# A change to a kernel

A Trainium2 kernel in Tile. Each change is traced through the code before it is run; then its result is given, and at the end why.

## The inputs

From the reference program:

~~~python
D_MODEL = 1024
BATCH = 1
SEQ = 1024
DEPTH = 2
CTX_LEN = 256
GRID_W = 64
EPS = 1e-6
N_MOD = 6
HEAD_DIM = 64
ATTN_WIDTH = D_MODEL // 2
N_HEADS = ATTN_WIDTH // HEAD_DIM
N_KV_HEADS = 2
Q_PER_KV = N_HEADS // N_KV_HEADS
ROPE_THETA = 10000.0
ATTN_BLOCK = 128
SSD_WIDTH = D_MODEL - ATTN_WIDTH
SSD_HEAD_DIM = 64
SSD_HEADS = SSD_WIDTH // SSD_HEAD_DIM
SSD_GROUPS = 2
HEADS_PER_GROUP = SSD_HEADS // SSD_GROUPS
D_STATE = 128
CONV_WIDTH = 5
SSD_CHUNK = 128
D_FF = -(-8 * D_MODEL // (3 * 256)) * 256
Q_DIM = N_HEADS * HEAD_DIM
KV_DIM = N_KV_HEADS * HEAD_DIM
BC_DIM = SSD_GROUPS * D_STATE
XBC_DIM = SSD_WIDTH + 2 * BC_DIM
IN_DIM = Q_DIM + 2 * KV_DIM + SSD_WIDTH + XBC_DIM + SSD_HEADS
IN_SPLITS = (Q_DIM, Q_DIM + KV_DIM, Q_DIM + 2 * KV_DIM, Q_DIM + 2 * KV_DIM + SSD_WIDTH,
             Q_DIM + 2 * KV_DIM + SSD_WIDTH + XBC_DIM)
kernel_name = 'hybrid_attn_ssd_dit_trunk'
_drawn_inputs = setup_inputs
def setup_inputs(seed: int = 0) -> dict:
    key = jax.random.key(seed)
    ks = jax.random.split(key, 24)
    f32 = jnp.float32
    L = DEPTH
    def nrm(k, shape, scale):
        return jax.random.normal(k, shape, f32) * scale
    def gain(k, shape):
        return 1.0 + 0.05 * jax.random.normal(k, shape, f32)
    dt0 = jnp.exp(jax.random.uniform(ks[14], (L, 2, SSD_HEADS), f32, math.log(1e-3), math.log(1e-1)))
    dt_bias = dt0 + jnp.log(-jnp.expm1(-dt0))
    a_log = jnp.log(jax.random.uniform(ks[15], (L, 2, SSD_HEADS), f32, 1.0, 16.0))
    nk = jax.random.split(ks[6], 4)
    return {
        'x': nrm(ks[0], (BATCH, SEQ, D_MODEL), 1.0),
        'c': nrm(ks[1], (BATCH, D_MODEL), 1.0),
        'ctx': nrm(ks[2], (BATCH, CTX_LEN, D_MODEL), 1.0),
        'c_ctx': nrm(ks[3], (D_MODEL,), 1.0),
        'w_mod': nrm(ks[4], (L, D_MODEL, N_MOD * D_MODEL), 0.5 * D_MODEL ** -0.5),
        'b_mod': nrm(ks[5], (L, N_MOD * D_MODEL), 0.02),
        'norm_mix_pre': gain(nk[0], (L, D_MODEL)),
        'norm_mix_post': gain(nk[1], (L, D_MODEL)),
        'norm_ffn_pre': gain(nk[2], (L, D_MODEL)),
        'norm_ffn_post': gain(nk[3], (L, D_MODEL)),
        'w_in': nrm(ks[10], (L, D_MODEL, IN_DIM), D_MODEL ** -0.5),
        'q_norm': gain(ks[11], (L, HEAD_DIM)),
        'k_norm': gain(ks[12], (L, HEAD_DIM)),
        'conv_w': nrm(ks[13], (L, CONV_WIDTH, XBC_DIM), CONV_WIDTH ** -0.5),
        'conv_b': nrm(ks[16], (L, XBC_DIM), 0.02),
        'dt_bias_fwd': dt_bias[:, 0],
        'dt_bias_bwd': dt_bias[:, 1],
        'a_log_fwd': a_log[:, 0],
        'a_log_bwd': a_log[:, 1],
        'd_skip': 1.0 + 0.1 * jax.random.normal(ks[17], (L, SSD_HEADS), f32),
        'ssd_norm': gain(ks[18], (L, SSD_WIDTH)),
        'w_out': nrm(ks[19], (L, D_MODEL, D_MODEL), D_MODEL ** -0.5),
        'w_gate': nrm(ks[20], (L, D_MODEL, D_FF), D_MODEL ** -0.5),
        'w_up': nrm(ks[21], (L, D_MODEL, D_FF), D_MODEL ** -0.5),
        'w_down': nrm(ks[22], (L, D_FF, D_MODEL), D_FF ** -0.5),
    }
def setup_inputs(seed=0):
    import zlib
    import numpy as np
    out = dict(_drawn_inputs(seed))
    spreads = {}
    factors = {'ctx': 5.034,
     'norm_ffn_post': 2.768,
     'q_norm': 8.0,
     'k_norm': 8.0,
     'conv_b': 5.386,
     'd_skip': 3.893,
     'ssd_norm': 2.801}
    for name, (base, spread) in spreads.items():
        noise = np.random.default_rng([zlib.crc32(name.encode()), seed]).standard_normal(out[name].shape)
        drawn = base * np.exp(spread * noise) if base else spread * noise
        out[name] = jnp.asarray(drawn.astype(out[name].dtype))
    for name, factor in factors.items():
        out[name] = (out[name] * factor).astype(out[name].dtype)
    return out
~~~

## The kernel

This version passes the check below. Parts that the changes do not touch are left out, as marked.

~~~python
import itertools
from contextlib import ExitStack
import numpy as np
import concourse.bass as bass
import concourse.bacc as bacc
import concourse.tile as tile
from concourse import mybir
F32 = mybir.dt.float32
F32R = mybir.dt.float32r
AF = mybir.ActivationFunctionType
ALU = mybir.AluOpType
AX = mybir.AxisListType
PSUM = bass.MemoryType.PSUM
DRAM = bass.MemoryType.DRAM
P = 128
D = 1024
KT = D // P
CTX = 256
LAT = 1024
TOK = CTX + LAT
NT = TOK // P
NCT = CTX // P
DEPTH = 2
NH = 8
HD = 64
DFF = 2816
NFF = DFF // P
EPS = 1e-6
ROWW = CTX + LAT + 6
XW = D
# ... lines 31 to 47 left out
class Trunk:
    def __init__(self, nc, tc, es, I, out):
        self.nc, self.tc, self.es, self.I, self.out = nc, tc, es, I, out
        pool = lambda name, **kw: es.enter_context(tc.tile_pool(name=name, reuse_waits="tile", **kw))
# ... lines 52 to 58 left out
        self.psm = es.enter_context(tc.tile_pool(name="psm", bufs=1, space=PSUM, reuse_waits="tile"))
        self.grp = pool("grow", bufs=1)
        self.dr = es.enter_context(tc.tile_pool(name="dr", bufs=1, space=DRAM))
        c = self.cst.tile([P, 6 * P + 2 * NT], F32, name="cst_all")
# ... lines 63 to 65 left out
        self.pick = self.cst.tile([64, 2 * NT], F32R, name="pick")
        nc.vector.tensor_copy(self.pick, c[0:64, 6 * P:6 * P + 2 * NT])
        ir = self.cst.tile([P, P], F32R, name="ident_r")
        nc.vector.tensor_copy(ir, self.ident)
        self.ident_r = ir
        self.junk = self.cst.tile([P, 512], F32, name="junk")
        self.mhalf = self.cst.tile([P, 16], F32, name="mhalf")
        nc.gpsimd.memset(self.mhalf, -0.5)
        d = lambda name, shape: self.dr.tile(shape, F32, name=name)
        self.mod_d = [d(f"mod{l}", [2, 6 * D]) for l in range(DEPTH)]
        self.x_d = [d(f"xs{i}", [TOK, D]) for i in range(2 * DEPTH)]
# ... lines 77 to 79 left out
        self.k_d = [d(f"k{l}", [P, 2, TOK]) for l in range(DEPTH)]
        self.v_d = [d(f"v{l}", [NT, P, 256]) for l in range(DEPTH)]
        self.ea_d = [d(f"ea{l}", [2, NT, 8, P]) for l in range(DEPTH)]
        self.h_d = [d(f"hs{l}", [NT, P, 2, 512]) for l in range(DEPTH)]
        self.mix_d = [d(f"mix{l}", [NT, P, 1024]) for l in range(DEPTH)]
        self.cols = {}
    def psw(self):
        return self.psm.tile([P, 512], F32, tag="w", bufs=5, name="ps_w")
    def pss(self):
        return self.psm.tile([P, 512], F32, tag="s", bufs=3, name="ps_s")
    def x(self, dt=F32, n=D):
        t = self.xp.tile([P, XW], F32, tag="x", name="xt")
        return t[:, :n] if dt is F32 else t[:, :n].bitcast(dt)
    def s2(self, dt=F32, n=512):
        t = self.s2p.tile([P, 512], F32, tag="s2", name="s2t")
        return t[:, :n] if dt is F32 else t[:, :n].bitcast(dt)
    def split(self, hi, lo, src, eng=None):
        self.nc.scalar.copy(hi, src)
        (eng or self.nc.vector).tensor_tensor(lo, src, hi.bitcast(F32), op=ALU.subtract)
    RING = 5
    def unit(self, parts, shape, dst=None, eng=None):
        nc = self.nc
        n = int(np.prod(shape))
        r = self.raw.tile([P, 1024], F32, tag="raw", name="raw_t")
        rv = r[:, :n].rearrange("p (a b) -> p a b", a=shape[0])
        for sl, ap in parts:
            nc.sync.dma_start(rv[:, :, sl], ap)
        w = dst if dst is not None else self.wr.tile([P, 2, 1024], F32R, tag="w", name="w_t")
        self.split(w[:, 0, :n], w[:, 1, :n], r[:, :n], eng)
        return w[:, :, :n].rearrange("p s (a b) -> p s a b", a=shape[0])
    def plan(self):
        I = self.I
        seq = []
        kp = lambda w, a, b: w[:, a:b].rearrange("(k p) n -> p k n", p=P)
        def chunk(l, name, c0, n, extra=None):
            w = I["w_in"][l]
            for i in range(KT // 2):
                rows = w[i * 2 * P:(i + 1) * 2 * P]
                parts = [(slice(0, n), kp(rows, c0, c0 + n))]
                m = n
                if extra:
                    parts.append((slice(n, n + extra[1]), kp(rows, extra[0], extra[0] + extra[1])))
                    m = n + extra[1]
                seq.append(((l, name, i), parts, (2, m)))
        for l in range(DEPTH):
            for ct in range(8):
                c0 = 1280 + ct * P
                seq.append(((l, "xbc", ct), [(slice(0, P), kp(I["w_in"][l], c0, c0 + P))], (KT, P)))
            chunk(l, "kv", 512, 256, (2304, 8))
            chunk(l, "q", 0, 512)
            chunk(l, "z", 768, 512)
            for kt in range(self.RING):
                seq.append(((l, "o", kt), [(slice(0, 1024), I["w_out"][l][kt * P:(kt + 1) * P, :].unsqueeze(1))], (1, 1024)))
            for grp in range(2 if l == 0 else 1):
                order = [("g", 0), ("u", 0), ("d", 0)]
                for ff in range(1, NFF):
                    order += [("g", ff), ("u", ff), ("d", ff)]
                for kind, ff in order:
                    if kind == "d":
                        seq.append(((l, kind, grp, ff), [(slice(0, 1024), I["w_down"][l][ff * P:(ff + 1) * P, :].unsqueeze(1))], (1, 1024)))
                    else:
                        w = I["w_gate" if kind == "g" else "w_up"][l]
                        seq.append(((l, kind, grp, ff), [(slice(0, P), kp(w, ff * P, (ff + 1) * P))], (KT, P)))
        self.seq, self.nemit, self.freed, self.U = seq, 0, set(), {}
    def pump(self):
        while self.nemit < len(self.seq):
            i = self.nemit
            if i >= self.RING and self.seq[i - self.RING][0] not in self.freed:
                return
            key, parts, shape = self.seq[i]
            self.U[key] = self.unit(parts, shape, None, None if key[1] in "zo" else self.nc.gpsimd)
            self.nemit += 1
    def free(self, *key):
        self.freed.add(key)
        del self.U[key]
        self.pump()
    def mm3(self, out, st, mv, first, last):
        mm = self.nc.tensor.matmul
        mm(out, st[0], mv[0], start=first, stop=False)
        mm(out, st[0], mv[1], start=False, stop=False)
        mm(out, st[1], mv[0], start=False, stop=last)
    def rstd(self, ss, n, w=1):
        nc = self.nc
        r = self.sm.tile([P, 16], F32, tag="rstd", name="rstd_t")[:, :w]
        nc.gpsimd.tensor_scalar(r, ss, 1.0 / n, EPS, op0=ALU.mult, op1=ALU.add)
        nc.gpsimd.tensor_tensor(r, r, self.mhalf[:, :w], op=ALU.pow)
        return r
    def row_rstd(self, parts, n):
        nc = self.nc
        ss = self.sm.tile([P, 4], F32, tag="ss", name="ss_t")
        for i, a in enumerate(parts):
            nc.scalar.activation(self.junk[:, :a.shape[-1]], a, AF.Square, accum_out=ss[:, i:i + 1])
        if len(parts) == 2:
            nc.gpsimd.tensor_tensor(ss[:, 2:3], ss[:, 0:1], ss[:, 1:2], op=ALU.add)
            return self.rstd(ss[:, 2:3], n)
        return self.rstd(ss[:, 0:1], n)
    def silu_c(self):
        nc = self.nc
        ps = self.psw
        c16 = self.cst.tile([16, P], F32, name="c16")
        nc.sync.dma_start(c16[0:8], self.I["c"].rearrange("o (k p) -> (o k) p", p=P))
        nc.sync.dma_start(c16[8:16], self.I["c_ctx"].rearrange("(k p) -> k p", p=P))
        nc.scalar.activation(c16, c16, AF.Silu)
        t = ps()
        nc.tensor.transpose(t[:, 0:16], c16, self.ident[:16, :16])
        self.cT = self.cst.tile([P, KT, 32], F32, name="cT")
        nc.vector.memset(self.cT, 0.0)
        nc.vector.tensor_copy(self.cT[:, :, 0:2], t[:, 0:16].rearrange("p (v k) -> p k v", v=2))
    def mod_section(self, l, sec, tiles, ps):
        nc = self.nc
        acc = ps()
        for kt in range(KT):
            r = tiles(kt)
            for j in range(4):
                nc.tensor.matmul(acc[32 * j:32 * j + 32, 0:256], self.cT[:, kt, :], r[:, j * 256:(j + 1) * 256], start=kt == 0,
                                 stop=kt == KT - 1, tile_position=(0, 32 * j))
            if kt < KT - 1:
                yield
        bm = self.s2(n=256)
        nc.gpsimd.memset(bm, 0.0)
        for j in range(4):
            c0 = sec * D + j * 256
            nc.sync.dma_start(bm[32 * j:32 * j + 2], self.I["b_mod"][l:l + 1, c0:c0 + 256].broadcast_to([2, 256]))
        nc.vector.tensor_tensor(bm, bm, acc[:, 0:256], op=ALU.add)
        for j in range(4):
            nc.sync.dma_start(self.mod_d[l][:, sec * D + j * 256:sec * D + (j + 1) * 256], bm[32 * j:32 * j + 2])
        yield
    def mod_src(self, l, sec, kt):
        return self.I["w_mod"][l, kt * P:(kt + 1) * P, sec * D:(sec + 1) * D]
    def mod_stream(self, l, secs, ps):
        for sec in secs:
            def tiles(kt):
                r = self.raw.tile([P, 1024], F32, tag="raw", name="raw_m")
                self.nc.sync.dma_start(r, self.mod_src(l, sec, kt))
                return r
            yield from self.mod_section(l, sec, tiles, ps)
    def mod_first(self):
        st = {}
        for sec, tag in ((0, "hb"), (1, "ha")):
            st[sec] = self.big.tile([P, KT, 1024], F32, tag=tag, name="mod_st")
            for kt in range(KT):
                self.nc.sync.dma_start(st[sec][:, kt], self.mod_src(0, sec, kt))
        for sec in range(2):
            for _ in self.mod_section(0, sec, lambda kt: st[sec][:, kt], self.psw):
                pass
    def mod_cols(self, l, which):
        nc = self.nc
        ps = self.psw
        s0 = 3 * which
        rows = self.s2(n=P)
# ... lines 230 to 237 left out
        cc = self.cst.tile([P, 40], F32, name=f"cols{l}{which}")
# ... lines 239 to 243 left out
    def pre_scale(self, xs):
        for a in xs:
            r = self.row_rstd([a[:, 0:512], a[:, 512:1024]], D)
            self.nc.gpsimd.tensor_scalar(a, a, r, 1.0, op0=ALU.mult, op1=ALU.mult)
    def pre_flip(self, xs, span, i, l, which):
        nc = self.nc
        ps = self.psw
        cc = self.cols[l, which]
        n = len(xs) * P
# ... lines 253 to 255 left out
        dst = self.hT[nm]
        for k2 in range(0, KT, 2):
            t = ps()
            h = self.s2()
            for k in range(2):
                kt = k2 + k
                for j, a in enumerate(xs):
                    nc.tensor.transpose(t[:, k * n + j * P:k * n + (j + 1) * P], a[:, kt * P:(kt + 1) * P], self.ident)
            for k in range(2):
                kt = k2 + k
                nc.scalar.activation(h[:, k * n:(k + 1) * n], t[:, k * n:(k + 1) * n], AF.Identity,
                                     bias=cc[:, 8 * v + kt:8 * v + kt + 1], scale=cc[:, 16 + 8 * v + kt:17 + 8 * v + kt])
            hv = h[:, 0:2 * n].rearrange("p (k n) -> p k n", k=2)
            hi = dst[:, k2:k2 + 2, 0, col0:col0 + n]
            nc.gpsimd.tensor_scalar(hi, hv, 1.0, 1.0, op0=ALU.mult, op1=ALU.mult)
            nc.vector.tensor_tensor(dst[:, k2:k2 + 2, 1, col0:col0 + n], hv, hi.bitcast(F32), op=ALU.subtract)
    def x_src(self, i, t):
        if i < 0:
            return self.I["ctx"][0, t * P:(t + 1) * P, :] if t < NCT else self.I["x"][0, (t - NCT) * P:(t - NCT + 1) * P, :]
        return self.x_d[i][t * P:(t + 1) * P, :]
    def hT_alloc(self, which):
        n = CTX if which == "hc" else 512
        return self.big.tile([P, KT, 2, n], F32R, tag=which, name=which)
    def hslice(self, t):
        if t < 2:
            return self.hT["hc"], t * P
        if t < 6:
            return self.hT["ha"], (t - 2) * P
        return self.hT["hb"], (t - 6) * P
    SPANS = (("hc", 0, 256), ("ha", 256, 512), ("hb", 768, 512))
    def w_tok(self, l, name, m, tiles, proc, filler=None):
        tail = None
        for t in tiles:
            h, o = self.hslice(t)
            p = self.pss()
            for kt in range(KT):
                u = self.U[l, name, kt // 2]
                self.mm3(p[:, :m], (h[:, kt, 0, o:o + P], h[:, kt, 1, o:o + P]), (u[:, 0, kt % 2], u[:, 1, kt % 2]),
                         kt == 0, kt == KT - 1)
                if t == tiles[-1] and kt % 2:
                    self.free(l, name, kt // 2)
            nxt = proc(t, p)
# ... lines 298 to 304 left out
    def xbc(self, l, filler=None, before=()):
        nc, tc = self.nc, self.tc
        ps = self.psw
        cw = self.cst.tile([P, 8, 6], F32, name=f"convw{l}")
        rows = self.s2(n=P)
# ... lines 310 to 314 left out
        def rowbuf():
            row = self.convp.tile([P, ROWW], F32, tag="row", name="row")
            nc.gpsimd.memset(row[:, 0:2], 0.0)
            nc.gpsimd.memset(row[:, 258:260], 0.0)
            nc.gpsimd.memset(row[:, ROWW - 2:ROWW], 0.0)
            return row
        def mm(ct, row, span):
            nm, t0, n = span
            h = self.hT[nm]
            u = self.U[l, "xbc", ct]
            p = self.pss()
            for kt in range(KT):
                self.mm3(p[:, :n], (u[:, 0, kt], u[:, 1, kt]), (h[:, kt, 0, :], h[:, kt, 1, :]), kt == 0, kt == KT - 1)
            o = 2 if nm == "hc" else t0 + 4
            nc.scalar.copy(row[:, o:o + n], p[:, :n])
        def conv_part(ct, row, o0, n):
            acc = self.x(n=n)
            nc.scalar.activation(acc, row[:, o0 + 2:o0 + 2 + n], AF.Identity, bias=cw[:, ct, 5:6], scale=cw[:, ct, 2:3])
            for k in (0, 1, 3, 4):
                nc.vector.scalar_tensor_tensor(acc, row[:, o0 + k:o0 + k + n], cw[:, ct, k:k + 1], acc, op0=ALU.mult, op1=ALU.add)
            nc.scalar.activation(acc, acc, AF.Silu)
            runs = [(0, 0, CTX), (258, CTX, 512)] if o0 == 0 else [(0, o0 - 2, n)]
            for at, t0, m in runs:
                if ct >= 4:
                    nc.scalar.dma_start(self.bc_d[l][ct - 4, :, t0:t0 + m], acc[:, at:at + m])
                if ct < 6:
                    p = ps()
                    for j in range(0, m, P):
                        nc.tensor.transpose(p[:, j:j + P], acc[:, at + j:at + j + P], self.ident)
                    o = self.s2(n=m)
                    nc.scalar.copy(o, p[:, :m])
                    nc.scalar.dma_start(self.xtok_d[l][t0:t0 + m, ct * P:(ct + 1) * P].rearrange("(t p) n -> p t n", p=P),
                                        o.rearrange("p (t n) -> p t n", n=P))
        def conv(ct, row, ctx):
            conv_part(ct, row, *((0, 770) if ctx else (258, 512)))
            conv_part(ct, row, 770, 512)
        with tc.tile_pool(name=f"conv{l}", bufs=4, reuse_waits="tile") as self.convp:
            rows = [rowbuf() for ct in range(4)]
            before = dict(before)
            for span in self.SPANS:
                for f in before.get(span, ()):
                    f()
                for ct in range(4):
                    mm(ct, rows[ct], span)
                    if span is self.SPANS[-1]:
                        self.free(l, "xbc", ct)
            for ct in range(4, 8):
                conv(ct - 4, rows[ct - 4], True)
                rows.append(rowbuf())
                for span in self.SPANS:
                    if ct < 6 or l == 0 or span[0] != "hc":
                        mm(ct, rows[ct], span)
                    if filler:
                        filler()
                self.free(l, "xbc", ct)
            for ct in range(4, 8):
                conv(ct, rows[ct], ct < 6 or l == 0)
    def rope_tab(self, tab, wname, l):
        nc = self.nc
        tv = tab.rearrange("p (t n) -> p t n", n=2 * HD)
        nc.sync.dma_start(tv, self.I["rope"].rearrange("(t p) n -> p t n", p=P))
        nc.gpsimd.tensor_tensor(tv, tv, self.qkw[l, wname].unsqueeze(1).broadcast_to([P, NT - NCT, 2 * HD]), op=ALU.mult)
        return tv
    def qk(self, l, t, p, nh, wname, tab, qn, b):
# ... lines 379 to 383 left out
        ss = self.sm.tile([P, 8], F32, tag="ss8", name="ss8")[:, :nh]
# ... lines 385 to 401 left out
    def kv_proc(self, l, t, p, tab):
# ... lines 403 to 413 left out
        def tail():
            pt = self.psw()
            for g in range(2):
                nc.tensor.transpose(pt[:, g * P:(g + 1) * P].bitcast(F32R), ks[:, g].rearrange("p c d -> p (c d)"), self.ident_r)
            ko = xk[:, 512:768]
            nc.scalar.copy(ko, pt[:, 0:256])
            nc.scalar.dma_start(self.k_d[l][:, :, t * P:(t + 1) * P], ko.bitcast(F32).rearrange("p (g n) -> p g n", g=2))
        return tail
    def q_proc(self, l, t, p, tab):
# ... lines 423 to 426 left out
        def tail():
            o = self.x(F32R)
            for g in range(2):
                pt = self.psw()
                for h in range(4):
                    nc.tensor.transpose(pt[:, h * P:(h + 1) * P].bitcast(F32R), st[:, 4 * g + h].rearrange("p c d -> p (c d)"), self.ident_r)
                nc.scalar.copy(o[:, g * 512:(g + 1) * 512], pt)
            nc.scalar.dma_start(self.q_d[l][t], o.bitcast(F32))
        return tail
    def load_qkw(self, l):
        nc = self.nc
        self.qkw = getattr(self, "qkw", {})
        for nm in ("q_norm", "k_norm"):
            w = self.cst.tile([P, 2 * HD], F32, tag=nm, name=f"{nm}{l}")
            a = self.I[nm][l:l + 1, :]
            nc.sync.dma_start(w[:, 0:64], a.broadcast_to([P, 64]))
            nc.sync.dma_start(w[:, 64:96], a[:, 32:64].broadcast_to([P, 32]))
            nc.sync.dma_start(w[:, 96:128], a[:, 0:32].broadcast_to([P, 32]))
            self.qkw[l, nm] = w
    def ssd_prep(self, l, kv):
        nc = self.nc
        ps = self.psw
        n = NT * 8
        bias = self.sm.tile([P, 16], F32, tag="dtb", bufs=2, name="dtbias")
        A = self.sm.tile([P, 16], F32, tag="dtA", bufs=2, name="dtA")
        self.dsk = kv.tile([P, 8], F32, name="dsk")
# ... lines 453 to 458 left out
        dt = self.dt = kv.tile([P, 2, NT, 8], F32, name="dt")
        dtf = dt[:].rearrange("p d t h -> p (d t h)")
        bb = lambda a, d: a[:, 8 * d:8 * d + 8].unsqueeze(1).broadcast_to([P, NT, 8])
        v4 = lambda a: a.rearrange("p (d t h) -> p d t h", d=2, h=8)
        for d in range(2):
            nc.vector.tensor_tensor(dt[:, d], self.dt_raw[:], bb(bias, d), op=ALU.add)
        nc.vector.scalar_tensor_tensor(u, dtf, -1.0, dtf, op0=ALU.mult, op1=ALU.max)
        nc.scalar.activation(u, u, AF.Exp, scale=-1.0)
        nc.vector.tensor_scalar(v, u, 2.0, None, op0=ALU.add)
        nc.vector.reciprocal(v, v)
        nc.vector.tensor_tensor(u, u, v, op=ALU.mult)
        nc.vector.tensor_tensor(v, u, u, op=ALU.mult)
        nc.vector.tensor_scalar(w, v, 1.0 / 17.0, 1.0 / 15.0, op0=ALU.mult, op1=ALU.add)
        for m in (13.0, 11.0, 9.0, 7.0, 5.0, 3.0, 1.0):
            nc.vector.tensor_tensor(w, w, v, op=ALU.mult)
            nc.vector.tensor_scalar(w, w, 1.0 / m, None, op0=ALU.add)
        nc.vector.scalar_tensor_tensor(w, u, 2.0, w, op0=ALU.mult, op1=ALU.mult)
        nc.vector.scalar_tensor_tensor(dtf, dtf, 0.0, w, op0=ALU.max, op1=ALU.add)
        for d in range(2):
            nc.vector.scalar_tensor_tensor(v4(u)[:, d], dt[:, d], -1.0, bb(A, d), op0=ALU.mult, op1=ALU.mult)
        ex = self.ex = kv.tile([P, 3, 2, NT, 8], F32, name="ex")
# ... lines 480 to 496 left out
        nc.gpsimd.memset(er[0:64], 0.0)
        nc.sync.dma_start(er[0:2 * NT], self.ea_d[l].rearrange("d t h p -> (d t) (h p)"))
        self.eaT = kv.tile([64, 1024], F32R, name="eaT")
        nc.scalar.copy(self.eaT, er[0:64])
        nc.vector.tensor_tensor(self.eaT[32:32 + 2 * NT], er[0:2 * NT], self.eaT[0:2 * NT].bitcast(F32), op=ALU.subtract)
    ORDER = (tuple(range(NT)), (1, 0) + tuple(range(NT - 1, 1, -1)))
    def ssd_states(self, l):
        nc = self.nc
        hb8 = lambda a: a.unsqueeze(2).broadcast_to([P, 8, HD])
        v8 = lambda a: a.rearrange("p (h d) -> p h d", d=HD)
        need = lambda c: l == 0 or c >= NCT
        H = [None, None]
        zero = self.s2()
        nc.gpsimd.memset(zero, 0.0)
        for d in range(2):
            c0 = self.ORDER[d][0]
            if need(c0):
                nc.scalar.dma_start(self.h_d[l][c0, :, d], zero)
        for k in range(NT - 1):
            for d in range(2):
                c, cn = self.ORDER[d][k], self.ORDER[d][k + 1]
                xb = self.x(n=768)
                nc.sync.dma_start(xb, self.xtok_d[l][c * P:(c + 1) * P, :])
                nc.vector.tensor_tensor(v8(xb[:, 0:512]), v8(xb[:, 0:512]), hb8(self.ex[:, 1, d, c]), op=ALU.mult)
                p = self.psw()
                for g in range(2):
                    nc.tensor.matmul(p[:, g * 256:(g + 1) * 256], xb[:, 512 + g * P:512 + (g + 1) * P], xb[:, g * 256:(g + 1) * 256],
                                     start=True, stop=True)
                nxt = self.s2()
                if H[d] is None:
                    nc.scalar.copy(nxt, p)
                else:
                    nc.gpsimd.tensor_tensor(v8(nxt), v8(H[d]), hb8(self.ex[:, 2, d, c]), op=ALU.mult)
                    nc.vector.tensor_tensor(nxt, nxt, p, op=ALU.add)
                H[d] = nxt
                if need(cn):
                    nc.scalar.dma_start(self.h_d[l][cn, :, d], nxt)
            yield
    def ssd(self, l, lp):
        nc = self.nc
        hb8 = lambda a: a.unsqueeze(2).broadcast_to([P, 8, HD])
        v8 = lambda a: a.rearrange("p (h d) -> p h d", d=HD)
        nrm = self.grp.tile([P, D], F32, tag="grow", name="ssd_nrm")[:, 0:512]
        nc.sync.dma_start(nrm, self.I["ssd_norm"][l:l + 1, :].broadcast_to([P, 512]))
        def decays(c):
            L = [lp.tile([P, 1024], F32, tag="L", bufs=4, name="ssd_L") for d in range(2)]
            for d in range(2):
                nc.gpsimd.affine_select(L[d].rearrange("p (h n) -> p h n", h=8), self.dt[:, d, c].unsqueeze(2).broadcast_to([P, 8, P]),
                                        pattern=[[0, 8], [1, P]], compare_op=ALU.is_equal, fill=0.0, base=0, channel_multiplier=-1)
                i = d * NT + c
                for h in range(2):
                    ea = self.pss()
# ... lines 549 to 555 left out
        def chunk(c, W):
# ... lines 557 to 561 left out
            nc.sync.dma_start(hin, self.h_d[l][c])
            pg = self.psw()
            for g in range(2):
                nc.tensor.matmul(pg[:, g * P:(g + 1) * P], bc[:, g], bc[:, 2 + g], start=True, stop=True)
            pi = [self.psw(), self.psw()]
            for d in range(2):
                for g in range(2):
                    nc.tensor.matmul(pi[d][:, g * 256:(g + 1) * 256], bc[:, 2 + g], hin[:, d, g * 256:(g + 1) * 256], start=True, stop=True)
            v4 = lambda a: a.rearrange("p (g h n) -> p g h n", g=2, h=4)
            nc.vector.tensor_tensor(v4(W), v4(W), pg[:, 0:256].rearrange("p (g n) -> p g n", g=2).unsqueeze(2).broadcast_to([P, 2, 4, P]),
                                    op=ALU.mult)
            py = self.psw()
            for h in range(8):
                nc.tensor.matmul(py[:, h * HD:(h + 1) * HD], W[:, h * P:(h + 1) * P], xt[:, h * HD:(h + 1) * HD], start=True, stop=True)
# ... lines 576 to 579 left out
        def finish(c, py, y, y2, xt):
# ... lines 581 to 587 left out
            nc.vector.scalar_tensor_tensor(y, y, r, nrm, op0=ALU.mult, op1=ALU.mult)
            pt = self.psw()
            for k in range(4):
                nc.tensor.transpose(pt[:, k * P:(k + 1) * P], y[:, k * P:(k + 1) * P], self.ident)
            m = self.x(F32R).rearrange("p (k s n) -> p k s n", k=4, s=2)
            self.split(m[:, :, 0], m[:, :, 1], pt.rearrange("p (k n) -> p k n", k=4))
            nc.scalar.dma_start(self.mix_d[l][c].rearrange("p (k s n) -> p k s n", k=4, s=2), m.bitcast(F32))
        cs = list(range(0 if l == 0 else NCT, NT))
        zs, mid = {}, {}
        def gate(t, p):
            zs[t] = self.s2()
            nc.scalar.activation(zs[t], p, AF.Silu)
        Ws = {cs[0]: decays(cs[0])}
        def steps():
            for i in range(len(cs) + 1):
                if i + 1 < len(cs):
                    Ws[cs[i + 1]] = decays(cs[i + 1])
                if i < len(cs):
                    mid[i] = chunk(cs[i], Ws.pop(cs[i]))
                if i:
                    finish(cs[i - 1], *mid.pop(i - 1))
                yield
        return gate, steps()
    def gate_row(self, l, sec, wname, v):
        nc = self.nc
        g = self.grp.tile([P, D], F32, tag="grow", name="gate_row")
        w = self.x()
        nc.sync.dma_start(g, self.mod_d[l][v:v + 1, sec * D:(sec + 1) * D].broadcast_to([P, D]))
        nc.sync.dma_start(w, self.I[wname][l:l + 1, :].broadcast_to([P, D]))
        nc.gpsimd.tensor_tensor(g, g, w, op=ALU.mult)
        return g
    def postnorm(self, halves, acc, t, grow, src, dst, pool_add=False):
        nc = self.nc
        r = self.row_rstd(halves, D)
        xt = self.x()
        nc.sync.dma_start(xt, self.x_src(src, t))
        for i in range(2):
            s = slice(i * 512, (i + 1) * 512)
            nc.vector.scalar_tensor_tensor(acc[:, s], halves[i], r, grow[:, s], op0=ALU.mult, op1=ALU.mult)
        (nc.gpsimd if pool_add else nc.vector).tensor_tensor(xt, xt, acc, op=ALU.add)
        nc.scalar.dma_start(dst, xt)
        return xt
    def attention(self, l, atp, filler=None, early=None):
        nc = self.nc
        ha = self.big.tile([P, 8192], F32, tag="ha", name="att_a")
        hb = self.big.tile([P, 8192], F32R, tag="hb", name="att_b")
        hc = self.big.tile([P, 4096], F32R, tag="hc", name="att_c")
        pbuf = [ha[:, i * TOK:(i + 1) * TOK] for i in range(6)]
        kst = hc[:, 0:2 * TOK].rearrange("p (g n) -> p g n", g=2)
        vst = atp.tile([P, NT, 2, P], F32R, name="vst")
        nc.gpsimd.dma_start(kst, self.k_d[l])
        nc.gpsimd.dma_start(vst.rearrange("p t g n -> p t (g n)"), self.v_d[l].rearrange("t p n -> p t n"))
        ptb = [hc[:, 3072:4096]] + [atp.tile([P, 1024], F32R, name=f"att_pt{i}") for i in range(2)]
        ptb = [a.rearrange("p (s n) -> p s n", s=2) for a in ptb]
        mxa = [hb[:, 6144 + i * 1024:7168 + i * 1024].rearrange("p (k s n) -> p k s n", k=4, s=2) for i in range(2)]
        count = {"p": 0, "t": 0}
        w = self.I["w_out"][l]
        wo = [self.U[l, "o", kt] for kt in range(self.RING)]
        for kt in range(self.RING, KT):
            i = kt - self.RING
            dst = hb[:, i * 2048:(i + 1) * 2048].rearrange("p (s n) -> p s n", s=2)
            wo.append(self.unit([(slice(0, 1024), w[kt * P:(kt + 1) * P, :].unsqueeze(1))], (1, 1024), dst))
        tiles = list(range(0 if l == 0 else NCT, NT))
        units = [(t, g, hp) for t in tiles for g in range(2) for hp in range(2)]
        qs, prs, lat = {}, {}, {}
        def load_q(t):
            qs[t] = []
            for c in range(2):
                q = self.x(F32R).rearrange("p (h n) -> p h n", h=NH)
                src = self.q_d[l][t, 64 * c:64 * c + 64].rearrange("p (h n) -> p h n", h=NH)
                for r in range(2):
                    nc.gpsimd.dma_start(q[64 * r:64 * r + 64], src)
                qs[t].append(q)
        def scores(u):
            t, g, hp = u
            nk = (NCT if t < NCT else NT) * P
            if t not in qs:
                load_q(t)
            pr = []
            for h in range(2):
                hd = 4 * g + 2 * hp + h
                pb = pbuf[count["p"] % 6][:, :nk]
                count["p"] += 1
                st = self.sm.tile([P, 8], F32, tag="att", bufs=12, name="att_st")
                n = 0
                for j in range(0, nk, 512):
                    m = min(512, nk - j)
                    s = self.pss()
                    for c in range(2):
                        nc.tensor.matmul(s[:, :m], qs[t][c][:, hd], kst[:, g, j:j + m], start=c == 0, stop=c == 1)
                    nc.vector.tensor_scalar(pb[:, j:j + m], s[:, :m], -0.125, None, op0=ALU.mult, op1=ALU.min, accum_out=st[:, n:n + 1])
                    n += 1
                nmx = st[:, 0:1]
                if n > 1:
                    nmx = st[:, 3:4]
                    nc.vector.tensor_reduce(nmx, st[:, 0:n], axis=AX.X, op=ALU.min)
                nc.scalar.activation(pb, pb, AF.Exp, bias=nmx, scale=-1.0, accum_out=st[:, 4:5])
                nc.vector.reciprocal(st[:, 5:6], st[:, 4:5])
                nc.gpsimd.tensor_scalar(pb, pb, st[:, 5:6], 1.0, op0=ALU.mult, op1=ALU.mult)
                pr.append(pb)
            prs[u] = pr
        def values(u):
            t, g, hp = u
            nk = NCT if t < NCT else NT
            pr = prs.pop(u)
            av = self.psw()[:, 0:256]
            for k2 in range(0, nk, 2):
                tp = self.psw()
                for k in range(2):
                    for h in range(2):
                        nc.tensor.transpose(tp[:, (2 * k + h) * P:(2 * k + h + 1) * P], pr[h][:, (k2 + k) * P:(k2 + k + 1) * P], self.ident)
                pt = ptb[count["t"] % 3]
                count["t"] += 1
                self.split(pt[:, 0], pt[:, 1], tp)
                for k in range(2):
                    for c in range(2):
                        kt = k2 + k
                        nc.tensor.matmul(av, vst[:, kt, g], pt[:, c, k * 256:(k + 1) * 256], start=kt == 0 and c == 0,
                                         stop=kt == nk - 1 and c == 1)
            lo = self.s2(n=256)
            nc.scalar.copy(lo[0:64], av[64:128])
            o = self.s2(n=P)
            for r in range(2):
                nc.vector.tensor_tensor(o[64 * r:64 * r + 64], av[0:64, r * P:(r + 1) * P], lo[0:64, r * P:(r + 1) * P], op=ALU.add)
            ma = mxa[t % 2]
            self.split(ma[:, 2 * g + hp, 0], ma[:, 2 * g + hp, 1], o)
        grow = {}
        def oproj(t):
            v = 1 if t < NCT else 0
            if v not in grow:
                grow[v] = self.gate_row(l, 2, "norm_mix_post", v)
            ms = self.x(F32R).rearrange("p (k s n) -> p k s n", k=4, s=2)
            nc.gpsimd.dma_start(ms, self.mix_d[l][t].rearrange("p (k s n) -> p k s n", k=4, s=2))
            halves = [self.psw(), self.psw()]
            one = lambda n, kt: self.mm3(halves[n], *([(a[:, 0], a[:, 1]) for a in (
                mxa[t % 2][:, kt] if kt < 4 else ms[:, kt - 4], wo[kt][:, :, 0, n * 512:(n + 1) * 512])]), kt == 0, kt == KT - 1)
            if t == tiles[-1]:
                for kt in range(KT):
                    for n in range(2):
                        one(n, kt)
                    if kt < self.RING:
                        self.free(l, "o", kt)
            else:
                for n in range(2):
                    for kt in range(KT):
                        one(n, kt)
            self.postnorm(halves, self.x(), t, grow[v], 2 * l - 1, self.x_d[2 * l][t * P:(t + 1) * P, :])
        scores(units[0])
        for i, u in enumerate(units):
            if i + 1 < len(units):
                scores(units[i + 1])
            if early and i == len(units) - 1:
                early(0)
            values(u)
            if filler:
                filler()
            if i % 4 == 3 and i > 3:
                oproj(tiles[i // 4 - 1])
        if early:
            early(1)
        oproj(tiles[-1])
        if early:
            early(2)
    def pre_load(self, span, i, src):
        t = span[1] // P + 2 * i
        xs = [self.x(), self.x()]
        for j in range(2):
            self.nc.sync.dma_start(xs[j], self.x_src(src, t + j))
        return xs
    def pre_pair(self, span, i, src, l, which):
        xs = self.pre_load(span, i, src)
        self.pre_scale(xs)
        return lambda: self.pre_flip(xs, span, i, l, which)
    def ffn(self, l, grp, spans, acc, filler=None, done=None, hook=None):
        nc = self.nc
        hid = {}
        LAST = NFF - 2
        def gateup(ff, hook=None):
            us = {kind: self.U[l, kind, grp, ff] for kind in "gu"}
            for i, (nm, t0, n) in enumerate(spans):
                if i and hook:
                    hook()
                h = self.hT[nm]
                ps = {}
                for kind in "gu":
                    u = us[kind]
                    p = ps[kind] = self.psw()
                    for kt in range(KT):
                        self.mm3(p[:, :n], (u[:, 0, kt], u[:, 1, kt]), (h[:, kt, 0, :], h[:, kt, 1, :]), kt == 0, kt == KT - 1)
                    if i == len(spans) - 1:
                        self.free(l, kind, grp, ff)
                s = self.s2(n=n)
                nc.scalar.activation(s, ps["g"][:, :n], AF.Silu)
                nc.vector.tensor_tensor(s, s, ps["u"][:, :n], op=ALU.mult)
                hd = self.x(F32R, n=2 * n).rearrange("p (s n) -> p s n", s=2)
                self.split(hd[:, 0], hd[:, 1], s)
                hid[ff, nm] = hd
        def down(ffs):
            us = [self.U[l, "d", grp, ff] for ff in ffs]
            for nm, t0, n in spans:
                hds = [hid.pop((ff, nm)) for ff in ffs]
                for o in range(0, n, P):
                    t = (t0 + o) // P
                    for c in range(2):
                        s = slice(c * 512, (c + 1) * 512)
                        p = self.pss()
                        for i, (u, hd) in enumerate(zip(us, hds)):
                            self.mm3(p, (hd[:, 0, o:o + P], hd[:, 1, o:o + P]), (u[:, 0, 0, s], u[:, 1, 0, s]), i == 0, i == len(ffs) - 1)
                        if ffs[0] == 0:
                            nc.scalar.copy(acc[t][:, s], p)
                        else:
                            nc.vector.tensor_tensor(acc[t][:, s], acc[t][:, s], p, op=ALU.add)
                    if done and ffs[0] == LAST:
                        done(t)
            for ff in ffs:
                self.free(l, "d", grp, ff)
        fill = (lambda: next(filler, None)) if filler else lambda: None
        gateup(0, hook)
        fill()
# ... lines 807 to 812 left out
        down([LAST, LAST + 1])
    def finish(self, l, t, acc, pool_add=False):
        v = 1 if t < NCT else 0
        if self.fgrow[0] != (l, v):
            self.fgrow = ((l, v), self.gate_row(l, 5, "norm_ffn_post", v))
        a = acc[t]
        dst = self.x_d[1][t * P:(t + 1) * P, :] if l == 0 else self.out[0, (t - NCT) * P:(t - NCT + 1) * P, :]
        return self.postnorm([a[:, 0:512], a[:, 512:1024]], a, t, self.fgrow[1], 2 * l, dst, pool_add)
def emit(nc, tc, I, out, dump=None):
    with ExitStack() as es:
        k = Trunk(nc, tc, es, I, out)
        k.hT, k.fgrow = {}, (None, None)
        k.plan()
        SC, SA, SB = k.SPANS
        tiles = list(range(NT))
        step = lambda g: lambda *a: next(g, None)
        k.silu_c()
        k.mod_first()
# ... lines 831 to 835 left out
        k.pre_pair(SA, 1, -1, 0, 0)()
        late = {SB: [lambda i=i: k.pre_pair(SB, i, -1, 0, 0)() for i in range(2)]}
        def drain(*gs):
            for g in gs:
                for _ in g:
                    pass
        for l in range(DEPTH):
            ms = k.mod_stream(0, (2, 3, 4), k.psw) if l == 0 else iter(())
            k.load_qkw(l)
            k.xbc(l, step(ms), late)
            with tc.tile_pool(name=f"kv{l}", bufs=1, reuse_waits="tile") as kv:
                k.dt_raw = k.cst.tile([P, NT, 8], F32, tag="dt_raw", name="dt_raw")
                qt = tiles if l == 0 else tiles[NCT:]
                tab = k.rope_tab(k.x(), "k_norm", l)
                k.w_tok(l, "kv", 264, tiles, lambda t, p: k.kv_proc(l, t, p, tab), step(ms))
                k.ssd_prep(l, kv)
                tabq = k.rope_tab(kv.tile([P, 1024], F32, tag="L", bufs=4, name="rope_q"), "q_norm", l)
                st = k.ssd_states(l)
                k.w_tok(l, "q", 512, qt, lambda t, p: k.q_proc(l, t, p, tabq), lambda: (next(ms, None), next(st, None)))
                drain(ms, st)
                gate, ss = k.ssd(l, kv)
                k.w_tok(l, "z", 512, qt, gate, step(ss))
                drain(ss)
                k.mod_cols(l, 1)
            with tc.tile_pool(name=f"att{l}", bufs=1, reuse_waits="tile") as atp:
                fl = {}
                def early(stage):
                    if stage == 0:
                        fl[0] = k.pre_pair(SC if l == 0 else SA, 0, 2 * l, l, 1)
                    elif stage == 1:
                        if l == 0:
                            drain(m1)
                            k.mod_cols(1, 0)
                        fl[0]()
                        fl[1] = k.pre_pair(SA, l, 2 * l, l, 1)
                    else:
                        fl[1]()
                if l == 0:
                    m1 = itertools.chain(k.mod_stream(0, (5,), k.pss), k.mod_stream(1, range(6), k.pss))
                    k.attention(l, atp, lambda: (next(m1, None), next(m1, None)), early)
                else:
                    k.attention(l, atp, None, early)
            if dump and dump(k, l):
                return
            with tc.tile_pool(name=f"acc{l}", bufs=1, reuse_waits="tile") as accp:
                A = lambda t, tag, n: accp.tile([P, D], F32, tag=tag, bufs=n, name="ffn_acc")
                if l == 0:
                    acc = {t: A(t, "acc", 6) for t in range(6)}
                    def fill_a():
                        for i in range(2):
                            for _ in range(5):
                                yield
                            f = k.pre_pair(SB, i, 0, 0, 1)
                            yield
                            f()
                    k.ffn(0, 0, (SC, SA), acc, fill_a(), hook=lambda: k.pre_pair(SA, 1, 0, 0, 1)())
                    accb = {}
                    def fill_b():
                        pairs = ((SC, 0), (SA, 0), (SA, 1))
                        xs = {}
                        for n, (span, i) in enumerate(pairs):
                            t = span[1] // P + 2 * i
                            xs[n] = [k.finish(0, t + j, acc) for j in range(2)]
                            if n == 1:
                                accb.update({t: A(t, "acc", 6) for t in range(6, 10)})
                            yield
                            if n:
                                k.pre_flip(xs.pop(n - 1), *pairs[n - 1], 1, 0)
                            k.pre_scale(xs[n])
                        yield
                        k.pre_flip(xs.pop(2), *pairs[2], 1, 0)
                    ys = {}
                    def done_b(t):
                        ys[t] = k.finish(0, t, accb)
                        if t % 2:
                            k.pre_scale([ys[t - 1], ys[t]])
                    k.ffn(0, 1, (SB,), accb, fill_b(), done_b)
                    late = {SB: [lambda i=i: k.pre_flip([ys[6 + 2 * i], ys[7 + 2 * i]], SB, i, 1, 0) for i in range(2)]}
                else:
                    hc = k.big.tile([P, 4096], F32, tag="hc", name="acc_c")
                    acc = {t: hc[:, (t - 2) * D:(t - 1) * D] if t < 6 else A(t, "acc", 4) for t in range(NCT, NT)}
                    sb = [k.pre_pair(SB, 0, 2, 1, 1)]
                    def hook():
                        sb[0]()
                        k.pre_pair(SB, 1, 2, 1, 1)()
                    k.ffn(1, 0, (SA, SB), acc, None, lambda t: k.finish(1, t, acc, t % 2 == 1), hook)
NAMES = ["x", "c", "ctx", "c_ctx", "w_mod", "b_mod", "norm_mix_pre", "norm_mix_post", "norm_ffn_pre", "norm_ffn_post",
         "w_in", "q_norm", "k_norm", "conv_w", "conv_b", "dt_bias_fwd", "dt_bias_bwd", "a_log_fwd", "a_log_bwd", "d_skip",
         "ssd_norm", "w_out", "w_gate", "w_up", "w_down"]
def kernel(**inputs):
# ... lines 926 to 932 left out
    for name, a in arrays.items():
        I[name[3:]] = nc.dram_tensor(name, a.shape, mybir.dt.from_np(a.dtype), kind="ExternalInput").ap()
    out = nc.dram_tensor("out_x", (1, LAT, D), F32, kind="ExternalOutput").ap()
# ... lines 936 to 940 left out
~~~

## The check

Each version is built for the chip and then run in the instruction-level simulator with its race detector on. The run must end, and the outputs must be finite and agree with the reference within bounds. A version can fail by a data race, a semaphore race, a deadlock, NaN or inf, wrong values, a read of memory that it has not written, or a refusal by the build. The simulator fills memory that was never written with NaN and refuses most reads of bytes that still belong to an earlier tile. Tile gives a tile its slot at its first write; tiles of one tag take their slots in the order in which the code first writes them, while other ready work may be reordered; a deadlock over slots is found when the kernel is built. The race detector takes semaphore waits and drains, with what follows from them, as order. Queue order serves between TensorE's matmuls and transposes, except in the row-tile case below; on another engine it does not order a compute instruction's write after an earlier compute instruction's read, whatever the distance. It also counts as data races, when nothing orders them, two engines on one PSUM bank and 32-partition quadrant, reads included; two matmuls from different row tiles of one tiling mode into one bank and quadrant; and two Pool instructions in which different Q7 cores both read or both write the same 16 partitions, the cores being counted from each operand's start partition. A wait on an engine's compute instruction covers its earlier compute instructions. Most reads of SBUF or PSUM bytes last written under another tensor's name are refused, padding included.

## Change 1, to the kernel above

~~~diff
--- before.py
+++ after.py
@@ -686,12 +686,14 @@
                 nc.gpsimd.tensor_scalar(pb, pb, st[:, 5:6], 1.0, op0=ALU.mult, op1=ALU.mult)
                 pr.append(pb)
             prs[u] = pr
-        def values(u):
+        def values(u, op):
             t, g, hp = u
             nk = NCT if t < NCT else NT
             pr = prs.pop(u)
             av = self.psw()[:, 0:256]
             for k2 in range(0, nk, 2):
+                if k2 == 4 and nk == NT:
+                    next(op, None)
                 tp = self.psw()
                 for k in range(2):
                     for h in range(2):
@@ -718,34 +720,50 @@
                 grow[v] = self.gate_row(l, 2, "norm_mix_post", v)
             ms = self.x(F32R).rearrange("p (k s n) -> p k s n", k=4, s=2)
             nc.gpsimd.dma_start(ms, self.mix_d[l][t].rearrange("p (k s n) -> p k s n", k=4, s=2))
-            halves = [self.psw(), self.psw()]
-            one = lambda n, kt: self.mm3(halves[n], *([(a[:, 0], a[:, 1]) for a in (
-                mxa[t % 2][:, kt] if kt < 4 else ms[:, kt - 4], wo[kt][:, :, 0, n * 512:(n + 1) * 512])]), kt == 0, kt == KT - 1)
+            acc = self.x()
+            def one(p, n, kt):
+                m = mxa[t % 2][:, kt] if kt < 4 else ms[:, kt - 4]
+                u = wo[kt][:, :, 0, n * 512:(n + 1) * 512]
+                self.mm3(p, (m[:, 0], m[:, 1]), (u[:, 0], u[:, 1]), kt == 0, kt == KT - 1)
+            def post(halves):
+                self.postnorm(halves, acc, t, grow[v], 2 * l - 1, self.x_d[2 * l][t * P:(t + 1) * P, :])
             if t == tiles[-1]:
+                halves = [self.psw(), self.psw()]
                 for kt in range(KT):
                     for n in range(2):
-                        one(n, kt)
+                        one(halves[n], n, kt)
                     if kt < self.RING:
                         self.free(l, "o", kt)
-            else:
-                for n in range(2):
-                    for kt in range(KT):
-                        one(n, kt)
-            self.postnorm(halves, self.x(), t, grow[v], 2 * l - 1, self.x_d[2 * l][t * P:(t + 1) * P, :])
+                post(halves)
+                return
+            halves = []
+            for n in range(2):
+                p = self.psw()
+                for kt in range(KT):
+                    one(p, n, kt)
+                    if kt % 4 == 3:
+                        if kt == KT - 1:
+                            halves.append(acc[:, n * 512:(n + 1) * 512])
+                            nc.scalar.copy(halves[n], p)
+                            if n:
+                                post(halves)
+                        yield
         scores(units[0])
+        op = iter(())
         for i, u in enumerate(units):
             if i + 1 < len(units):
                 scores(units[i + 1])
             if early and i == len(units) - 1:
                 early(0)
-            values(u)
+            if i % 4 == 0 and i:
+                op = oproj(tiles[i // 4 - 1])
+            values(u, op)
             if filler:
                 filler()
-            if i % 4 == 3 and i > 3:
-                oproj(tiles[i // 4 - 1])
         if early:
             early(1)
-        oproj(tiles[-1])
+        for _ in oproj(tiles[-1]):
+            pass
         if early:
             early(2)
     def pre_load(self, span, i, src):
~~~

### Trace

Step 1. The hunks, in order.
- `values(u, op)`: takes a generator, and calls `next(op, None)` inside the `k2` loop when `k2 == 4 and nk == NT`.
- `oproj`: becomes a generator. `acc = self.x()` (tag "x") is created early. `one` takes the PSUM tile `p`. `post` wraps `postnorm`.
- Last tile: the same two PSUM halves, matmul order and `free` calls, then `post` and `return`.
- Other tiles: one `psw` tile per half, eight `mm3` each, a yield after kt 3 and kt 7. Each half is copied by ScalarE into `acc`, and `post` runs before the fourth yield.
- Unit loop: `op` starts empty. At i = 4, 8, ... it becomes `oproj(tiles[i // 4 - 1])`. The old call at `i % 4 == 3 and i > 3` is gone. The last tile is drained by a `for`.

Step 2. Trip count of the generator. `for n in range(2)` with `kt % 4 == 3` at kt 3 and 7 gives four yields. `post(halves)` runs before the fourth, so four `next` calls finish the work and a fifth is not needed. Each tile has four units (g, hp), so one `next` per unit is exactly enough, provided every unit reaches the `next`.

Step 3. Does every unit reach it? In `values`, `nk = NCT if t < NCT else NT`. With NCT = 2 and NT = 10, a latent tile runs k2 = 0, 2, 4, 6, 8 and calls `next` once. A context tile runs `range(0, 2, 2)`, which is only k2 = 0, and the guard `nk == NT` is false as well. A context unit never advances `op`.

Step 4. Layer 1: `tiles` is 2..9, all latent. At i = 4, `op = oproj(2)`, advanced by units 4..7 (tile 3). A middle trip, i = 16, takes `oproj(5)`, advanced by tile 6's units. At i = 28, `oproj(8)` is advanced by tile 9's units, and `oproj(9)` is drained after the loop. All eight tiles are covered.

Step 5. Layer 0: `tiles` is 0..9. Units 0..3 are tile 0, with `op` empty. At i = 4, `op = oproj(0)`; creating a generator runs none of its body. Units 4..7 belong to tile 1, a context tile, so there are zero `next` calls by step 3. At i = 8, `op = oproj(tiles[1])` overwrites it. Tile 0's generator is dropped without having started: no matmul, no `postnorm`, no store. `oproj(1)` then gets units 8..11 of tile 2, which do call `next`, so tile 1 and all later tiles complete.

Step 6. Could another line write tile 0's rows? The store for them is `nc.scalar.dma_start(dst, xt)` in `postnorm`, with dst `self.x_d[2 * l][t * P:(t + 1) * P, :]`, so `x_d[0][0:128]`. `finish` for layer 0 stores to `x_d[1]`, not `x_d[0]`. The final drain covers only `tiles[-1]` = 9. Among the printed lines no writer of `x_d[0]` rows 0..127 remains.

Step 7. Who reads them? At the last unit, i = 39, `early(0)` runs `k.pre_pair(SC, 0, 0, 0, 1)`. `pre_load` has t = 0 and issues `dma_start(xs[0], self.x_src(0, 0))`, and `x_src` returns `self.x_d[0][0:128]`. Those 128 x 1024 floats of the DRAM tile were never written in this version. `pre_scale` then squares that tile, and `pre_flip` spreads it into `hc`. Later `finish(0, 0, acc)` reads the same rows again through `src = 2 * l = 0`. In the simulator such bytes are NaN. The loss is fixed by the Python trace, so no schedule avoids it.

Step 8. Does the new long-lived PSUM tile starve tag "w"? Half n's `p` is first written at k2 = 4 of one unit and released by the copy at k2 = 4 of the next. Between them come three `tp`, the next `av` and two `tp`, with five slots. Under strict rotation the fifth later tile would need p's slot. But `av` in the unchanged code already outlives five `tp` tiles within one unit, so rotation cannot be the rule; slots come from a free pool. Live at once are `av`, `p` and one or two `tp`, at most four of five. No stall shows here.

Step 9. `mxa` reuse: while tile t's generator runs, units of t+1 write `mxa[(t + 1) % 2]`, the other buffer. Tile t+2 writes `mxa[t % 2]` only after the fourth `next` has issued all reads. Tile orders that write after the reads.

Step 10. New operands: `nc.scalar.copy(halves[n], p)` reads PSUM and writes fp32 SBUF, which ScalarE may do. `postnorm` then squares SBUF halves and runs `scalar_tensor_tensor` with `acc[:, s]` as both input and output, exactly the same bytes and all starting at partition 0; `finish` passes the same form. Both halves of `acc` are written before `post` reads them.

Step 11. `acc` and `ms` hold "x" slots over more units than before. The pool's `bufs` lies in the left-out part of `__init__`, so the room cannot be counted. The visible order of first writes (`ms`, `acc`, then `w` or `xt`) shows no cycle by itself.

Step 12. Weighing. The dropped `oproj(0)` in layer 0 is certain, and its first effect is a load of `x_d[0][0:128]`, memory that nothing wrote. NaN downstream is the consequence of that read, so a report as NaN is the nearest alternative; a slot deadlock over "x" is only possible. The forecast is a failure by a read of never-written memory.

Verdict before the run: it reads memory that it has not written, or goes out of bounds (chance of passing: 3 in 100).

### Result

The version produced NaN or inf.

~~~text
NonfiniteError: xs0_95 has 131072 nan elements, 100%
~~~

## Trying a fix

Step 5 found it: context units never reach `next(op, None)`, so `oproj(0)` is dropped in layer 0. The message's `xs0` is `x_d[0]`, and its 131072 NaN elements are tile 0's 128 x 1024 rows. Context units need their own `next`, at their only `k2`, which is 0.

~~~diff
--- before.py
+++ after.py
@@ -693,5 +693,5 @@
             av = self.psw()[:, 0:256]
             for k2 in range(0, nk, 2):
-                if k2 == 4 and nk == NT:
+                if k2 == (4 if nk == NT else 0):
                     next(op, None)
                 tp = self.psw()
~~~

Units 4 to 7 now advance `oproj(0)` four times, so its store precedes the read in `early(0)`. It reads `mxa[0]` while those units write `mxa[1]`, and finishes before unit 8. The new live set is `p`, `tp` and `av` in five slots; the "x" and "grow" uses match those of `oproj(2)`, which already built. A race hidden behind the NaN is the remaining risk, and a small one. Chance of passing: 90 in 100.

The patched version passed the check.

The run confirms the patch in the simulator; the patched version was not run on a chip. It cures the fault: `oproj(0)` gets its four advances in units 4 to 7, and its store is in the program again. It gives up no part of the change, though for a context tile the advance stands before the unit's first transposes. Draining `op` just before it is rebound should restore the store as well; that form was not run.

## Why change 1 failed

The deciding rule is Python's: a generator's body runs only when it is advanced, and rebinding its name discards the work left in it. Before the change `oproj` was a plain call at `i % 4 == 3 and i > 3`, outside `values`, so the number of `k2` trips in a unit could not matter.

On a chip. The fault would do harm there too: the store is absent from the program, and stale DRAM would be used (not run).

The trace in hindsight. Step 5 decided it, with step 7 naming the read. The simulator reported the NaN itself rather than refusing the read, which step 12 held as its nearest alternative.

Step 8 is false in saying "`av` in the unchanged code already outlives five `tp` tiles". A slot comes at first write, and the k2 = 0 `tp` is written before `av`'s first matmul, so only four `tp` follow (k2 = 2, 4, 6, 8). Its "rotation cannot be the rule" therefore does not follow.

The patched version keeps the long-lived `p`, `acc` and `ms`, so its pass settles the slot doubts of steps 8 and 11 for the build. Step 11 rested on the left-out pool size. Its order of first writes is also false: where `gate_row` runs, it writes `w` before `ms`, and when a further tile follows, `scores` has `load_q` write two `q` tiles of the same tag between `acc` and `xt`.

To carry over. When a call becomes a generator advanced from inside another loop, count the advances on the shortest trip of that loop, and check that the generator has done its last work before its name is rebound.
